# A change to a kernel

A Trainium2 kernel in Tile. Each change is traced through the code before it is run; then its result is given, and at the end why.

## The inputs

From the reference program:

~~~python
D_MODEL = 1024
BATCH = 1
SEQ = 512
DEPTH = 2
N_A_LAYERS = DEPTH // 2
N_B_LAYERS = DEPTH - N_A_LAYERS
LRU_WIDTH = D_MODEL * 3 // 2
LRU_BLOCKS = 16
LRU_BLOCK_W = LRU_WIDTH // LRU_BLOCKS
CONV_WIDTH = 4
LRU_C = 8.0
N_Q_HEADS = 16
N_KV_HEADS = 2
GROUP = N_Q_HEADS // N_KV_HEADS
HEAD_DIM = 64
ATT_WIDTH = N_Q_HEADS * HEAD_DIM
WINDOW = 128
BLOCK = 128
EPS = 1e-6
DEPTH_2 = 1
H_NSA = 4
H_DIL = 6
H_SB = 6
DIL_PAIRS = ((128, 1), (512, 4), (2048, 16))
N_DIL_GROUPS = len(DIL_PAIRS)
H_PER_DIL = H_DIL // N_DIL_GROUPS
CMP_LEN = 32
CMP_STRIDE = 16
CMP_HIDDEN = 128
SEL_BLOCK = 64
SEL_TOPK = 16
WIN_NSA = 512
Q_BLOCK = 128
D_FF = 4 * D_MODEL
N_SOFTMAX_HEADS = H_NSA + H_DIL
RMS_EPS = 1e-6
NEG_INF = -1e30
FORCE_BONUS = 1e4
NSA_Q_W = H_NSA * HEAD_DIM
NSA_KV_W = 6 * HEAD_DIM
NSA_GATE_W = 3 * H_NSA
DIL_W = 3 * H_DIL * HEAD_DIM
SB_W = 3 * H_SB * HEAD_DIM
D_PROJ = NSA_Q_W + NSA_KV_W + NSA_GATE_W + DIL_W + SB_W
D_CAT = (H_NSA + H_PER_DIL + H_SB) * HEAD_DIM
def setup_inputs(seed=0):
    out = dict(first_inputs(seed))
    for name, value in second_inputs(seed + 1).items():
        if name != "x":
            out[name + "_2"] = value
    return out
def setup_inputs(seed=0):
    import zlib
    import numpy as np
    out = dict(_drawn_inputs(seed))
    spreads = {}
    factors = {'a_norm_g': 4.885,
     'a_gate_r_b': 8.0,
     'a_gate_i_b': 8.0,
     'kv_norm_g': 8.0,
     'k_norm_g': 8.0,
     'b_norm_g': 8.0,
     'q_norm_g': 8.0,
     'sinks': 27.627,
     'norm_mix_2': 18.774,
     'norm_mlp_2': 27.88,
     'qk_gain_nsa_2': 40.587,
     'qk_gain_dil_2': 53.004,
     'cmp_pe_2': 24.816}
    for name, (base, spread) in spreads.items():
        noise = np.random.default_rng([zlib.crc32(name.encode()), seed]).standard_normal(out[name].shape)
        drawn = base * np.exp(spread * noise) if base else spread * noise
        out[name] = jnp.asarray(drawn.astype(out[name].dtype))
    for name, factor in factors.items():
        out[name] = (out[name] * factor).astype(out[name].dtype)
    return out
~~~

## The kernel

This version passes the check below. Parts that the changes do not touch are left out, as marked.

~~~python
from contextlib import ExitStack
from itertools import cycle
import numpy as np
import concourse.bass as bass
import concourse.tile as tile
from concourse import mybir
F32 = mybir.dt.float32
F32R = mybir.dt.float32r
I32 = mybir.dt.int32
AF = mybir.ActivationFunctionType
OP = mybir.AluOpType
AX = mybir.AxisListType
P = 128
S = 512
D = 1024
KT = D // P
NB = S // P
EPS = 1e-6
FAR = 1e32
BIG = 3e38
SL_B = [float(np.float32(2.0 ** (-8.0 * (h + 1) / 16))) for h in range(16)]
SL_2 = [float(np.float32(2.0 ** (-8.0 * (i + 1) / 10))) for i in range(10)]
SL_DIL = SL_2[:6]
SL_NSA = SL_2[6:]
LN2_HI = 0.693359375
LN2_LO = -2.12194440e-4
ORDER = mybir.DependencyInfo(mybir.DependencyClass.NoSync, mybir.DependencyReason.DATA)
HI = 0
POOL_FROM = (0, 0)
YS = 4
RL, HB, WD, ZB, SP_ = 3, 14, 8, 8, 12
POOL_S = [(), (), (), (0, 1, 2, 3)]
POOL_D = [(1, 3), (1, 3), (1, 3), (1, 3)]
NI = 0
WB = 6
A8, C4, RW, PB, YB = 4, 5, 5, 6, 3
R = [1.0, 6.0, 0.713, 4.0, 4.0, 6.0, 4.0, 2.0, 2.4, 4.0, 0.65, 4.0]
class Program:
    def __init__(self, ctx, tc, d):
        self.ctx, self.tc, self.nc, self.d = ctx, tc, tc.nc, d
        pool = lambda name, bufs: ctx.enter_context(tc.tile_pool(name=name, bufs=bufs))
        self.const = pool("const", 1)
        self.xp = pool("xres", 1)
        self.xh = pool("xhl", 2)
        self.wr = pool("wraw", 2)
        self.ws = pool("wsplit", WB)
        self.sm = pool("small", 40)
        self.psum = ctx.enter_context(tc.tile_pool(name="psum", bufs=1, space=bass.MemoryType.PSUM))
        self.flip = 0
        self.role = {}
    def phase(self, name, **roles):
        ph = ExitStack()
        self.tp = ph.enter_context(self.tc.tile_pool(name=name, bufs=1))
        self.roles(**roles)
        return ph
    def roles(self, **roles):
        for k, v in roles.items():
            self.role[k] = self.role[v] if v in self.role else cycle(v)
    def ps(self, role):
        tag = "b" + next(self.role[role])
        return self.psum.tile([P, 512], F32, name="ps_" + role, tag=tag, bufs=1)
    def small(self, n, name="c"):
        if name in ("nry", "r64", "rh"):
            return self.sm.tile([P, 8], F32, name=name, tag=name, bufs=2)[:, :n]
        if name in ("cms", "cry", "crt"):
            return self.sm.tile([P, 8], F32, name=name, tag=name, bufs=1)[:, :n]
        if name[:2] in ("ms", "hr", "nr", "nv"):
            return self.sm.tile([P, 32], F32, name=name, tag="sd", bufs=6)[:, :n]
        w = 8 if n <= 8 else 32
        return self.sm.tile([P, w], F32, name=name, tag=f"s{w}", bufs=30 if w == 8 else 4)[:, :n]
    def tmp(self, shape, tag, bufs, dt=F32, name=None):
        return self.tp.tile(shape, dt, name=name or tag, tag=tag, bufs=bufs)
    def nat(self, shape=(P, 512), dt=F32):
        return self.tmp(list(shape), "nat", self.nats, dt)
    def evac(self, out, in_):
        self.flip ^= 1
        if self.flip:
            self.nc.scalar.activation(out, in_, AF.Copy)
        else:
            self.nc.vector.tensor_copy(out, in_)
    def split(self, hi, lo, src, pool=False):
        self.nc.scalar.activation(hi, src, AF.Copy)
        self.low(lo, src, hi, pool)
    def low(self, lo, src, hi, pool):
        eng = self.nc.gpsimd if pool else self.nc.vector
        eng.tensor_tensor(lo, src, hi.bitcast(F32), OP.subtract)
    def rsqrt(self, v, n, name="rs"):
        nc = self.nc
        y = self.small(n, name + "y")
        t = self.small(n, name + "t")
        nc.vector.tensor_scalar(y.bitcast(I32), v.bitcast(I32), -0.5, 1597463007.0, OP.mult, OP.add)
        for _ in range(3):
            nc.vector.scalar_tensor_tensor(t, y, -0.5, y, OP.mult, OP.mult)
            nc.vector.tensor_tensor(t, t, v, OP.mult)
            nc.vector.scalar_tensor_tensor(y, t, 1.5, y, OP.add, OP.mult)
        return y
    def wchunk(self, src, n, kper, per, gains=None):
        nc = self.nc
        raw = self.wr.tile([P, 1024], F32, name="raw", tag="raw")
        nc.sync.dma_start(raw[:, :kper * n], src)
        out = []
        for k0 in range(0, kper, per):
            ks = range(k0, min(k0 + per, kper))
            m = len(ks) * n
            hi = self.ws.tile([P, 512], F32R, name="whi", tag="whi")[:, :m]
            lo = self.ws.tile([P, 512], F32R, name="wlo", tag="wlo")[:, :m]
            src_ = raw[:, k0 * n:k0 * n + m]
            nc.scalar.activation(hi, src_, AF.Copy)
            self.low(lo, src_, hi, self.pool_low)
            out.append((ks, hi.rearrange("p (k n) -> p k n", n=n), lo.rearrange("p (k n) -> p k n", n=n)))
        return out
    def linear(self, src, kt, n, xs, token_major, banks, kper=2):
        nc = self.nc
        nb = NB if token_major else n // P
        for c in range(kt // kper):
            for ks, hi, lo in self.wchunk(src[c], n, kper, 2 if n <= 256 else 1):
                for b in range(nb):
                    if c == 0 and ks[0] == 0:
                        banks.append(self.ps("d"))
                    for j in range(len(ks)):
                        k = c * kper + ks[j]
                        xhi, xlo = xs(k)
                        first, last = k == 0, k == kt - 1
                        m = slice(b * P, (b + 1) * P)
                        if token_major:
                            out = banks[b][:, :n]
                            nc.tensor.matmul(out, lhsT=xhi[:, m], rhs=hi[:, j], start=first, stop=False)
                            nc.tensor.matmul(out, lhsT=xhi[:, m], rhs=lo[:, j], start=False, stop=False)
                            nc.tensor.matmul(out, lhsT=xlo[:, m], rhs=hi[:, j], start=False, stop=last)
                        else:
                            nc.tensor.matmul(banks[b], lhsT=hi[:, j, m], rhs=xhi, start=first, stop=False)
                            nc.tensor.matmul(banks[b], lhsT=hi[:, j, m], rhs=xlo, start=False, stop=False)
                            nc.tensor.matmul(banks[b], lhsT=lo[:, j, m], rhs=xhi, start=False, stop=last)
                    yield
    def linear2(self, src, xs, outs, cls=False):
        nc = self.nc
        banks = []
        for c in range(2):
            for ks, hi, lo in self.wchunk(src[c], 256, 4, 2):
                for b in range(NB):
# ... lines 141 to 144 left out
                    for j in range(2):
                        k = 4 * c + ks[j]
                        xhi, xlo = xs(k)
                        for i, (a_, b_) in enumerate(((xhi, hi), (xhi, lo), (xlo, hi))):
                            mm = nc.tensor.matmul(out, lhsT=a_[:, t], rhs=b_[:, j], start=k == 0 and i == 0 and b % 2 == 0,
                                                  stop=k == KT - 1 and i == 2 and b % 2 == 1)
                            if k == 0 and i == 0:
                                if b % 2 == 0:
                                    opener = mm.ins
                                else:
                                    self.tc.add_manual_dep(mm.ins, opener.name, ORDER, reason="opens the bank")
                    yield
        outs += [banks[b // 2][:, b % 2 * 256:b % 2 * 256 + 256] for b in range(NB)]
    def run(self, *gens):
        for _ in self.mix(*gens):
            pass
    def mix(self, *gens):
        live = [list(g) + [0.0] if isinstance(g, tuple) else [g, 1.0, 0.0] for g in gens]
        while live:
            for item in list(live):
                item[2] += item[1]
                while item[2] >= 1.0 - 1e-9:
                    item[2] -= 1.0
                    try:
                        next(item[0])
                    except StopIteration:
                        live.remove(item)
                        break
            yield
    def setup(self):
        nc, d, const = self.nc, self.d, self.const
        t = lambda name, shape, dt=F32: const.tile(shape, dt, name=name)
        self.x = [self.xp.tile([P, S], F32, name=f"x{k}") for k in range(KT)]
        self.gains = t("gains", [P, 5, KT])
        self.ident = t("ident", [P, P])
        self.apar = t("apar", [P, 8, 12])
        self.ones = t("ones", [P, 1])
        self.fac = t("fac", [P, 32])
        nc.scalar.dma_start(self.gains, d["gains"])
        nc.vector.memset(self.ones, 1.0)
        self.load_x = True
    def warm(self):
        nc = self.nc
        z = self.tmp([P, 512], "tmp", 6)
        nc.vector.memset(z, 0.0)
        ps = self.ps("d")
        for i in range(4):
            nc.tensor.matmul(ps, lhsT=z[:, :P], rhs=z, start=i == 0, stop=i == 3)
    def prep(self, gain):
        self.x2 = [None, None]
        self.ready = {}
        self.x_gain = gain
    def early(self, n):
        for k in range(n):
            self.xs(k)
            yield
    def xs(self, k):
        nc = self.nc
        if k not in self.ready:
            if self.x2[k // 4] is None:
                self.x2[k // 4] = self.xh.tile([P, 4, 2, S], F32R, name="xhl", tag="xhl")
# ... lines 206 to 215 left out
        return self.ready[k]
    def stats(self, bank, sq_tile, rows=True, cls=False):
        nc = self.nc
        acc = []
# ... lines 220 to 250 left out
    def add_residual(self, banks, m0):
        for j, b in enumerate(banks):
            self.nc.vector.tensor_tensor(self.x[m0 + j], b, self.x[m0 + j], OP.add)
    def lam_const(self):
# ... lines 255 to 257 left out
        c = lambda name: self.const.tile([P, n], F32, name=name)
        z, q, r, p, w, u = (c(f"lam{i}") for i in range(6))
        qi = self.const.tile([P, n], I32, name="lamqi")
# ... lines 261 to 293 left out
    def layer_a(self):
        nc, d = self.nc, self.d
        self.pool_low = False
        with self.phase("a", d="012345", t="67"):
# ... lines 298 to 329 left out
            def gate(g):
                gt = []
                yield from self.linear(d["a_w_in"][2 * g + 1], KT, 384, self.xs, False, gt)
                out = []
                for j in range(3):
                    gn = tmp()
                    nc.vector.tensor_tensor(gn, gt[j], self.rb, OP.mult)
                    gg = t("gg", 6)
                    nc.scalar.activation(gg, gn, AF.Tanh, scale=0.5)
                    nc.vector.scalar_tensor_tensor(gg, gg, 1.0, gn, OP.add, OP.mult)
                    out.append(gg)
                st[g].append(out)
            def recur(g):
# ... lines 343 to 369 left out
                if g == 3:
                    y.append(self.xh.tile([P, 4, 2, S], F32R, name="y3", tag="xhl"))
# ... lines 372 to 413 left out
    def urgent(self):
        return self.tc.high_priority(HI)
    def take(self, banks, n):
        out = []
        with self.urgent():
            for t in range(NB):
                r = self.tmp([P, 256], "raw", self.raws) if n <= 256 else self.nat()
                self.evac(r[:, :n], banks[t][:, :n])
                out.append(r)
        return out
    def flip_in(self, src, n, role="t"):
        ps = self.ps(role)
        for i in range(n):
            self.nc.tensor.transpose(ps[:, i * P:(i + 1) * P], src(i), self.ident)
        return ps
    def stack(self, src, heads, dst, ts):
        src = src.rearrange("p (h e) -> p h e", h=heads)
        for h0 in range(0, heads, 4):
            s = self.tmp([P, 4, 2, 64], self.stk, self.stks, F32R, "stk")
            self.split(s[:, :, 0], s[:, :, 1], src[:, h0:h0 + 4], True)
            yield
            ps = self.flip_in(lambda i: s[:, i].rearrange("p c e -> p (c e)").bitcast(F32), 4)
            self.evac(dst[:, h0:h0 + 4, ts], ps.rearrange("p (h t) -> p h t", h=4))
        yield
    def double(self, src, heads, dst, ts):
        nc = self.nc
        s = self.tmp([P, heads, 2, 2, 64], self.stk, self.stks, F32R, "stk")
        v = src.unsqueeze(2).to_broadcast([P, heads, 2, 64])
        self.split(s[:, :, 0], s[:, :, 1], v)
        yield
        ps = self.flip_in(lambda i: s[:, i // 2, i % 2].rearrange("p u e -> p (u e)").bitcast(F32), 2 * heads)
        self.evac(dst[:, :, :, ts], ps[:, :2 * heads * P].rearrange("p (h c t) -> p h c t", h=heads, c=2))
        yield
    def softmax(self, p, sc, tab, slope, neg, den):
        nc = self.nc
        nc.vector.tensor_tensor_reduce(p, sc, tab, slope, BIG, OP.add, OP.min, neg)
        nc.scalar.activation(p, p, AF.Exp, bias=neg, scale=-1.0, accum_out=den)
    def acc(self, group, out, lhsT, rhs, last=False):
        mm = self.nc.tensor.matmul(out, lhsT=lhsT, rhs=rhs, start=not group, stop=last)
        for m in group if last else group[:1]:
            self.tc.add_manual_dep(mm.ins, m.name, ORDER, reason="one group per bank")
        group.append(mm.ins)
    def ptile(self):
        return self.tmp([P, self.pw], "p", self.pbs)
    def turned2(self, blocks):
        n = len(blocks) * P
        ps = self.flip_in(lambda i: blocks[i], len(blocks), "s")
        hi, lo = self.tmp([P, 512], "pt", 4, F32R, "pth"), self.tmp([P, 512], "pt", 4, F32R, "ptl")
        self.split(hi[:, :n], lo[:, :n], ps[:, :n])
        return hi, lo
    def vsplit(self, dst, src, heads, scale):
        v = src.rearrange("p (h e) -> p h e", h=heads)
        self.nc.scalar.activation(dst[:, :, 0:64], v, AF.Copy, scale=scale)
        self.nc.vector.scalar_tensor_tensor(dst[:, :, 64:128], v, scale, dst[:, :, 0:64].bitcast(F32), OP.mult, OP.subtract)
    def fold(self, out, o, n, j):
        if n == 512:
            for c in (0, 256):
                self.fold(out[:, c:c + 256], o[:, c:c + 256], 256, j)
            return
        a_, b_ = slice(64 * j, 64 * j + 64), slice(64 - 64 * j, 128 - 64 * j)
        t = self.tmp([P, 256], "fold", 2)
        tv = t if len(o.shape) == 2 else t.rearrange("p (a q) -> p a q", a=o.shape[1])
        ov = out if len(o.shape) == 2 else out.rearrange("p (a q) -> p a q", a=o.shape[1])
        self.nc.scalar.activation(tv[a_], o[b_], AF.Copy)
        self.nc.vector.tensor_tensor(ov[a_], o[a_], tv[a_], OP.add)
    def pipeline(self, units):
        depth = max(len(u) for u in units)
        for i in range(len(units) + depth - 1):
            for j in range(depth):
                if 0 <= i - j < len(units) and j < len(units[i - j]):
                    units[i - j][j]()
            yield
    @staticmethod
    def idle(n):
        for _ in range(n):
            yield
    @staticmethod
    def seq(*gs):
        for g in gs:
            yield from g
# ... lines 494 to 502 left out
            def consts():
                yield from self.idle(3)
                nc.sync.dma_start(self.rows, d["rows"].partition_broadcast(P))
                nc.sync.dma_start(self.fac, d["fac"])
                nc.sync.dma_start(near, d["near"])
                yield from self.idle(6)
                nc.vector.tensor_scalar(nsink, self.rows[:, 512:528], -1.0, None, OP.mult)
                nc.vector.tensor_tensor(gqk, self.rows[:, 0:64], self.rows[:, 64:128], OP.mult)
                yield from self.idle(5)
                nc.vector.tensor_scalar(self.rb, self.rb, 0.5, None, OP.mult)
# ... lines 513 to 517 left out
            def q_chunk(c, half):
                banks = []
                yield from self.linear2(d["b_w_q"][2 * c + half], self.xs, banks)
                if half == 0:
                    q[c] = big("q").rearrange("p a b s -> p (a b) s")
                raws = self.take(banks, 256)
                banks.clear()
                yield
                self.head_norm(raws, 4, self.fac[:, 8 * c + 4 * half:8 * c + 4 * half + 4])
                yield
                for t in range(NB):
                    yield from self.stack(raws[t], 4, q[c][:, 4 * half:4 * half + 4], slice(t * P, (t + 1) * P))
# ... lines 530 to 532 left out
                def xk(k):
                    t = x2[k // 4]
                    if k not in done:
                        done[k] = t[:, k % 4, 0], t[:, k % 4, 1]
                        g = self.gains[:, 1, k:k + 1]
                        nc.scalar.activation(done[k][0], self.x[k], AF.Copy, scale=g)
                        nc.vector.scalar_tensor_tensor(done[k][1], self.x[k], g, done[k][0].bitcast(F32), OP.mult, OP.subtract)
                    return done[k]
# ... lines 541 to 568 left out
            def attend(c):
                y[c] = big("y")
                units = []
                for hp in range(4):
                    ctx = {}
                    for b in range(NB):
                        units.append(unit(c, hp, b, ctx))
                yield from self.pipeline(units)
# ... lines 577 to 600 left out
                def s1b():
                    p, den = u["p"], u["den"]
                    nc.vector.reciprocal(den, den)
                    if c == 1 and (hp, b) >= POOL_FROM:
                        nc.gpsimd.tensor_tensor(p[:, :, :n], p[:, :, :n], den.unsqueeze(2).to_broadcast([P, 2, n]), OP.mult)
                        return
                    for j in range(2):
                        nc.vector.tensor_scalar(p[:, j, :n], p[:, j, :n], den[:, j:j + 1], None, OP.mult)
                def s2():
                    u["pt"] = self.turned2([u["p"][:, j, i * P:(i + 1) * P] for i in range(nk) for j in range(2)])
# ... lines 611 to 627 left out
                def s4():
                    if b == NB - 1 and (c, hp) in ready:
                        finish()
                    elif b == NB - 1:
                        late[c, hp] = finish
                def finish():
                    g = gate[c, hp]
                    nc.vector.tensor_tensor(g, g, ctx["y"], OP.mult)
                    self.split(y[c][:, hp, 0], y[c][:, hp, 1], g, True)
# ... lines 637 to 655 left out
    def switch(self, order):
        self.roles(d=order)
        return
        yield
    @staticmethod
    def head(gen, n):
        for _ in range(n):
            try:
                next(gen)
            except StopIteration:
                return
            yield
    def mixers(self):
        nc, d = self.nc, self.d
        self.pool_low, self.nats, self.pbs, self.stks, self.raws, self.pw, self.stk = True, 3, PB, 3, RW, 512, "nat"
        with self.phase("c", d="01", s="234", t="5", o="67"):
# ... lines 672 to 704 left out
            def stick_chunk(p):
                banks = []
                yield from self.linear(d["w_sqk"][p], KT, 256, self.xs, False, banks, kper=4)
                dst = tk["s", p] = qkt("sqk") if p else first
                for i in range(2):
                    r = self.nat()
                    nc.vector.tensor_tensor(r, banks[i], self.rb, OP.mult)
                    self.split(dst[:, i, 0], dst[:, i, 1], r, True)
                    yield
# ... lines 714 to 736 left out
            def v_chunk(g, dsts, off=0):
                banks = []
                yield from self.linear2(d["w_g"][g], self.xs, banks, cls=off > 0)
                tiles = dsts()
                for b in range(NB):
                    for i in range(2):
                        self.vsplit(tiles[i][:, b], banks[b][:, i * P:i * P + P], 2, self.rstd[:, off + b:off + b + 1])
                    yield
            def stick_v():
                for i in (1, 2):
                    vst[i] = c4("vst", [P, NB, 2, P])
                return vst[1], vst[2]
            def dil_v():
                for i in ("d1", "d2"):
                    vst[i] = c4("vd", [P, NB, 2, P])
                return vst["d1"], vst["d2"]
            def q_chunk():
                banks = []
                yield from self.linear2(d["w_g"][0], self.xs, banks)
                tk["nq"] = a8("nq", [P, 4, S])
                raws = self.take(banks, 256)
                banks.clear()
                yield
                self.head_norm(raws, 4, self.fac[:, 16:20])
                yield
                for b in range(NB):
                    yield from self.stack(raws[b], 4, tk["nq"], slice(b * P, (b + 1) * P))
# ... lines 764 to 779 left out
            def dil_chunk(g, name, gains, fac, off):
# ... lines 781 to 788 left out
                for b in range(NB):
# ... lines 790 to 795 left out
                    yield
            def scores(out, q, k, rows, qs, ks):
                for i, (a_, b_) in enumerate(((0, 0), (0, 1), (1, 0))):
                    nc.tensor.matmul(out, lhsT=q[rows, a_, qs], rhs=k[rows, b_, ks], start=i == 0, stop=i == 2)
            def stick(p):
                ctx = {}
                return [stick_unit(p, j, bp, ctx) for j in range(2) for bp in range(2)]
# ... lines 803 to 806 left out
                    def f():
                        b = 2 * bp + k
                        n = (b + 1) * P
                        sc = self.ps("s")
                        qk = tk["s", pr]
                        scores(sc[:, :n], qk[:, 0], qk[:, 1], rows, slice(b * P, n), slice(0, n))
                        beta, fail = self.ptile(), self.ptile()
                        nc.scalar.activation(fail[:, :n], sc[:, :n], AF.Sigmoid, scale=-0.125)
                        nc.scalar.activation(beta[:, :n], sc[:, :n], AF.Sigmoid, scale=0.125)
                        nc.gpsimd.tensor_tensor(beta[:, b * P:n], beta[:, b * P:n], tri, OP.mult)
                        nc.vector.tensor_tensor_scan(fail[:, :n][:, ::-1], fail[:, :n][:, ::-1],
                                                     scanm[:, 512 - n:][:, ::-1], 1.0, OP.mult, OP.max)
                        nc.vector.tensor_tensor(beta[:, :n - 1], beta[:, :n - 1], fail[:, 1:n], OP.mult)
                        u["p"].append(beta)
                    return f
                def s2():
                    blk = lambda k, i: u["p"][k][:, i * P:(i + 1) * P]
                    for i0 in range(0, 2 * bp + 2, 2):
                        ii = [i for i in (i0, i0 + 1) if i <= 2 * bp + 1]
                        u["pt"].append(self.turned2([blk(k, i) for i in ii for k in range(2) if k or i <= 2 * bp]))
# ... lines 827 to 844 left out
            def compress():
                for c in range(2):
# ... lines 847 to 856 left out
                    for part in range(4):
# ... lines 858 to 860 left out
                        r1 = raw1.rearrange("p (l n) -> p l n", n=P)
                        self.split(both[:, :, 0], both[:, :, 1], r1, True)
                        for j in range(4):
                            l = part * 4 + j
# ... lines 865 to 881 left out
                    ps = self.ps("k")
                    nc.tensor.matmul(ps[:, 0:64], lhsT=h4.rearrange("p a n -> p (a n)"), rhs=w2[:, c], start=True, stop=True)
                    if c == 1:
                        nc.vector.tensor_copy(vc[:, 0:64], ps[:, 0:64])
# ... lines 886 to 896 left out
                    s = [self.tmp([P, 2, 64], "tiny", 4, F32R, "kn") for _ in range(2)]
                    self.split(s[0], s[1], kn.unsqueeze(1).to_broadcast([P, 2, 64]), True)
                    pt = self.flip_in(lambda i: s[i].rearrange("p u e -> p (u e)").bitcast(F32), 2, "k")
                    self.evac(kc, pt[:, :256].rearrange("p (c t) -> p c t", c=2)[:, :, 0:32])
                    yield
            def cmp_unit(b):
                u = {}
                b4 = lambda v: v.unsqueeze(2).to_broadcast([P, 4, 32])
                def s1():
                    sc = self.ps("s")
                    for h in range(4):
                        for i in range(2):
                            nc.tensor.matmul(sc[:, 32 * h:32 * h + 32], lhsT=tk["nq"][:, h, b * P:(b + 1) * P], rhs=kc[:, i],
                                             start=i == 0, stop=i == 1)
                    s = u["s"] = tiny([P, 4, 32])
                    ng, dn, cf = self.small(4, "cng"), self.small(4, "cdn"), self.small(4, "ccf")
                    nc.vector.tensor_tensor(s, sc[:, :P].rearrange("p (h n) -> p h n", h=4),
                                            ctab[:, b].unsqueeze(1).to_broadcast([P, 4, 32]), OP.add)
                    nc.vector.tensor_tensor(s, s, b4(self.fac[:, 28:32]), OP.mult)
                    nc.vector.tensor_reduce(ng, s, AX.X, OP.min)
                    nc.vector.tensor_scalar(ng, ng, 1e29, None, OP.min)
                    nc.vector.tensor_tensor(s, s, b4(ng), OP.subtract)
                    nc.scalar.activation(s, s, AF.Exp, scale=-1.0)
                    nc.vector.tensor_reduce(dn, s, AX.X, OP.add)
                    nc.vector.tensor_scalar(dn, dn, 1e-30, None, OP.max)
                    nc.vector.reciprocal(cf, dn)
                    nc.vector.tensor_tensor(cf, cf, g12[:, b].rearrange("p (h c) -> p h c", h=4)[:, :, 0], OP.mult)
                    nc.vector.tensor_tensor(s, s, b4(cf), OP.mult)
                def s2():
                    ps = self.flip_in(lambda i: u["s"].rearrange("p h n -> p (h n)"), 1, "s")
                    nc.vector.tensor_tensor(ct[:, b], ps[:, :P].unsqueeze(1).to_broadcast([P, 2, P]),
                                            hsel.unsqueeze(2).to_broadcast([P, 2, P]), OP.mult)
                return [s1, s2]
            def nsa(pr):
                ctx = {}
                return [nsa_unit(pr, b, r, ctx) for b in range(NB) for r in range(2)]
            def nsa_unit(pr, b, r, ctx):
                n = (b + 1) * P
                u = {"p": [], "pt": []}
                def s1():
                    den, neg = self.small(2, "den"), self.small(2, "neg")
                    scs = [self.ps("s") for _ in range(2)]
                    for j in range(2):
                        for i in range(2):
                            nc.tensor.matmul(scs[j][:, :n], lhsT=tk["nq"][:, 2 * pr + j, b * P:n], rhs=tk["nk"][:, r, i, :n],
                                             start=i == 0, stop=i == 1)
                    for j in range(2):
                        p = self.ptile()
                        self.softmax(p[:, :n], scs[j][:, :n], cons[:, 512 - n:512], SL_NSA[2 * pr + j], neg[:, j:j + 1], den[:, j:j + 1])
                        u["p"].append(p)
                    u["den"] = den
                def s2():
                    den = u["den"]
                    nc.vector.reciprocal(den, den)
                    c = 6 * pr + 1 + r
                    nc.vector.tensor_tensor(den, den, g12[:, b, c:c + 4:3], OP.mult)
                    for j in range(2):
                        p = u["p"][j]
                        nc.gpsimd.tensor_tensor(p[:, :n], p[:, :n], den[:, j:j + 1].to_broadcast([P, n]), OP.mult)
                def s3():
                    for i0 in range(0, b + 1, 2):
                        u["pt"].append(self.turned2([u["p"][j][:, i * P:(i + 1) * P] for i in range(i0, min(i0 + 2, b + 1)) for j in range(2)]))
                def s4():
# ... lines 960 to 972 left out
                    if b == 1:
                        ctx["y"] = self.tmp([P, S], "y", YB)
                    ov = o.rearrange("p (b j q) -> p b j q", b=2, j=2)
                    half = ctx["y"][:, (b // 2) * 256:(b // 2) * 256 + 256]
                    for j in range(2):
                        self.fold(half, ov[:, :, j], 256, j)
                    if b == NB - 1:
                        cat[pr] = c4("cat", [P, 2, S], tag="cat")
                        self.split(cat[pr][:, 0], cat[pr][:, 1], ctx["y"], True)
                return [s1, s2, s3, s4]
            def dil_head(h, ctx):
                rows = slice(64 * h, 64 * h + 64)
                p0, p12 = [], []
                st = {}
                def near(bp):
                    def f():
                        if bp == 0:
                            st["n0"], st["d0"] = self.small(4, "n0"), self.small(4, "d0")
                            st["n1"], st["d1"] = self.small(8, "n1"), self.small(8, "d1")
                        sc = self.ps("s")
                        p = self.ptile()
                        for k in range(2):
                            b = 2 * bp + k
                            n = min(b + 1, 2) * P
                            scores(sc[:, 256 * k:256 * k + n], tk["dn"][:, 0], tk["dn"][:, 1], rows, slice(b * P, (b + 1) * P),
                                   slice((b + 1) * P - n, (b + 1) * P))
                        for k in range(2):
                            b = 2 * bp + k
                            n = min(b + 1, 2) * P
                            self.softmax(p[:, 256 * k:256 * k + n], sc[:, 256 * k:256 * k + n], cons[:, 768 - n:768],
                                         SL_DIL[h], st["n0"][:, b:b + 1], st["d0"][:, b:b + 1])
                        p0.append(p)
                    return f
                def far(g):
                    def f():
                        sc = self.ps("s")
                        p = self.ptile()
                        for c in range(4):
                            s = slice(c * P, (c + 1) * P)
                            scores(sc[:, s], tk["dq"][:, g], tk["dk"][:, g], rows, s, s)
                        for c in range(4):
                            s = slice(c * P, (c + 1) * P)
                            at = slice(4 * g + c, 4 * g + c + 1)
                            self.softmax(p[:, s], sc[:, s], cons[:, 768 + P * g:896 + P * g], SL_DIL[2 + 2 * g + h],
                                         st["n1"][:, at], st["d1"][:, at])
                        p12.append(p)
                    return f
                def merge():
                    v = nc.vector
                    g2 = lambda a: a.rearrange("p (g c) -> p g c", g=2)
                    over = lambda a: a.unsqueeze(1).to_broadcast([P, 2, 4])
                    n1, d1, n0, d0 = st["n1"], st["d1"], st["n0"], st["d0"]
                    m1, w1 = self.small(4, "m1"), self.small(8, "w1")
                    v.tensor_tensor(m1, n1[:, 0:4], n1[:, 4:8], OP.min)
                    v.tensor_tensor(g2(w1), g2(n1), over(m1), OP.subtract)
# ... lines 1028 to 1052 left out
                    for c in range(4):
                        nc.tensor.matmul(ps[:, 4 * c:4 * c + 4], lhsT=pick[1][:, c * P:(c + 1) * P], rhs=w0[:, 4:8], start=True, stop=True)
                    fb = self.small(16, "fb").rearrange("p (c b) -> p c b", c=4)
                    fc = self.small(4, "fc")
# ... lines 1057 to 1073 left out
                def diag(b):
                    return p0[b // 2][:, b % 2 * 256 + (P if b else 0):][:, :P]
                def prev(b):
                    return p0[b // 2][:, b % 2 * 256:b % 2 * 256 + P]
                def pv0(half):
                    def f():
                        if half == 0:
                            ctx["o"], ctx["g"] = self.ps("o"), []
                        blocks = []
                        for i in (half, half + 2):
                            blocks += [diag(i)] + ([prev(i + 1)] if i < 3 else [])
                        pt = self.turned2(blocks)
                        for k in range(2):
                            i = half + 2 * k
                            w = 256 if i < 3 else P
                            for e in range(2):
                                self.acc(ctx["g"], ctx["o"][:, i * P:i * P + w], vst["d0"][:, i, h], pt[e][:, 256 * k:256 * k + w],
                                         half + k + e == 3)
                        if half == 0:
                            return
                        if h == 0:
                            ctx["y"] = self.tmp([P, S], "y", YB)
                        self.fold(ctx["y"], ctx["o"], 512, h)
                        ctx["o"], ctx["g"] = self.ps("o"), []
                    return f
                def pv12(g):
                    def f():
                        pt = self.turned2([p12[g][:, c * P:(c + 1) * P] for c in range(4)])
                        for c in range(4):
                            for e in range(2):
                                self.acc(ctx["g"], ctx["o"][:, c * P:(c + 1) * P], vst["d1" if g == 0 else "d2"][:, c, h],
                                         pt[e][:, c * P:(c + 1) * P], g == 1 and c == 3 and e == 1)
                        if g == 1:
                            o = ctx["o"].rearrange("p (c n) -> p n c", c=4)
                            y = ctx["y"].rearrange("p (n c) -> p n c", c=4)
                            t = self.tmp([P, S], "y", YB).rearrange("p (n c) -> p n c", c=4)
                            other = slice(64 - 64 * h, 128 - 64 * h)
                            nc.scalar.activation(t[rows], o[other], AF.Copy)
                            nc.vector.tensor_tensor(y[rows], y[rows], o[rows], OP.add)
                            nc.gpsimd.tensor_tensor(y[rows], y[rows], t[rows], OP.add)
                            if h == 1:
                                tk["y", 3] = ctx["y"]
                    return f
                return [near(0), near(1), far(0), far(1)], [merge, scale], [pv0(0), pv0(1), pv12(0), pv12(1)]
            def dil():
                pk = self.tmp([P, 1032], "wct", 1, name="pick")
                pick[:] = [pk[:, :512], pk[:, 512:1024]]
                for i in range(2):
                    nc.sync.dma_start(pick[i], d["pick"][i])
                ctx = {}
                a_, b_ = dil_head(0, ctx), dil_head(1, ctx)
                for f in a_[0] + a_[1]:
                    f()
                    yield
                for f, g in zip(a_[2], b_[0]):
                    f()
                    g()
                    yield
                for f in b_[1] + b_[2]:
                    f()
                    yield
            pick = []
            nsa_q, nsa_k, raw, cmp = q_chunk(), k_chunk(), raw_chunk(), compress()
            svs, dvs = v_chunk(5, stick_v), v_chunk(6, dil_v, 4)
            ds = [dil_chunk(2, "dn", 2, self.fac[:, 20:24], 0), dil_chunk(3, "dq", 0, self.fac[:, 24:28], 4), dil_chunk(4, "dk", 4, None, 4)]
            ss = [stick_chunk(p) for p in range(3)]
            h = lambda g: self.head(g, 16)
            self.run(self.head(ss[0], 8), self.stats("t", lambda: self.ptile()[:, :S], cls=True), consts())
            self.roles(d="2346")
            self.run(self.head(raw, 32), ss[0])
            next(raw)
            self.roles(d="01", o="6", k="7")
            att = self.pipeline(stick(0))
            self.run(self.seq(h(nsa_q), h(nsa_k)), (att, R[4]), (self.seq(raw, self.mix(cmp, self.seq(self.idle(NI), nsa_q))), R[5]))
            self.run(att)
            self.roles(o="67")
            ct = self.tmp([P, 1032], "wct", 1, name="ct")[:, :1024].rearrange("p (b j q) -> p b j q", b=NB, j=2)
            un = nsa(0)
            att = self.pipeline(un[:2] + [cmp_unit(b) for b in range(NB)] + un[2:] + nsa(1))
            self.run(self.seq(h(ds[0]), h(ds[1]), h(dvs)),
                     (self.seq(raw, self.mix(cmp, self.seq(nsa_q, nsa_k)), self.mix((att, R[6]), self.seq(ds[0], ds[1]))), R[7]))
            self.run(att)
            self.run(h(ds[2]), dvs)
            att = self.seq(ds[2], dil())
            self.run(self.seq(self.head(ss[1], 8), h(svs), self.head(ss[2], 8)), (self.mix((att, R[8]), self.seq(self.idle(6), ss[1], svs)), R[9]))
            self.run(att)
            late = self.xh.tile([P, 4, 2, S], F32R, name="late", tag="xhl")
            self.split(late[:, 0, 0], late[:, 0, 1], tk["y", 0], True)
            parts = lambda k: cat[k] if k < 2 else late[:, k - 2]
            ys = lambda k: (parts(k)[:, 0], parts(k)[:, 1])
            att = self.seq(ss[2], self.pipeline(stick(1) + stick(2)))
            self.run(self.seq(*(self.out_part(d["w_out_2"][j][0:1], ys, j) for j in range(4))), (att, R[10]))
            self.run(att)
            for i, k in enumerate((3, 1, 2)):
                self.split(late[:, i + 1, 0], late[:, i + 1, 1], tk["y", k], True)
            self.roles(d="01234567")
            for j in range(4):
                if j == 2:
                    self.prep(self.gains[:, 4])
                self.run(self.out_part(d["w_out_2"][j][1:2], lambda k: ys(3 + k), j), (self.early(4) if j > 1 else self.idle(0), 1.0))
    def out_part(self, src, xs, j):
        banks = []
        yield from self.linear(src, 3, 256, xs, False, banks, kper=3)
        self.add_residual(banks, 2 * j)
        yield
    def mlp(self):
        nc, d = self.nc, self.d
        self.pool_low = False
        half = lambda n: slice(256 * n, 256 * n + 256)
        with self.phase("m", d="0123", t="7", e="4567"):
            t = lambda name, bufs: self.tmp([P, S], name, bufs)
            sums = [[t(f"v{n}{i}", 1) for i in range(2)] for n in range(7)]
            r2 = self.tmp([P, NB], "r2", 1)
            hs = {}
            v = nc.vector.tensor_tensor
            def up(g):
                banks = []
                yield from self.linear(d["w_up"][g], KT, 512, self.xs, False, banks)
                for j in range(4):
                    r = t("relu", RL)
                    hs[g, j] = t("hs", HB)
                    nc.scalar.activation(r, banks[j], AF.Relu)
                    nc.vector.scalar_tensor_tensor(hs[g, j], banks[j], 0.0, r, OP.max, OP.mult)
            def turned(n, h):
                ps = self.ps("d")
                for j in range(4):
                    nc.tensor.transpose(ps[:, j * P:(j + 1) * P], self.x[4 * h + j][:, n * P:(n + 1) * P], self.ident)
                return ps
            def down(c):
# ... lines 1203 to 1220 left out
                for n, (s, m, fs, fm) in enumerate(steps):
                    bank = [self.ps("e") for _ in range(2)]
                    ops = []
                    for p in range(4):
# ... lines 1225 to 1228 left out
                        sh, sl = (self.tmp([P, 256], "sp", SP_, F32R, n_) for n_ in ("sph", "spl"))
                        self.split(sh, sl, s[p], p in POOL_S[c])
                        wh, wl = (self.ws.tile([P, 512], F32R, name=n_, tag=n_) for n_ in ("whi", "wlo"))
                        self.split(wh, wl, m[p], p in POOL_D[c])
                        ops.append(((sh, wh), (sh, wl), (sl, wh)))
                        if c < 3 or n < 6:
# ... lines 1235 to 1244 left out
            def product(bank, ops, p, i):
                for k, (x_, y_) in enumerate(ops[0]):
                    nc.tensor.matmul(bank, lhsT=x_[:, i * P:(i + 1) * P], rhs=y_, start=p == 0 and k == 0, stop=p == 3 and k == 2)
            def collect(c, n, i, bank, s):
# ... lines 1249 to 1255 left out
                def finish(acc, part, tok, col, more=None):
                    r = r2[:, 2 * tok + i:2 * tok + i + 1]
                    v(acc, acc, part, OP.add)
                    nc.vector.scalar_tensor_tensor(acc, acc, r, turned(2 * tok + i, col), OP.mult, OP.add)
                    if more is not None:
                        nc.vector.scalar_tensor_tensor(acc, more, r, acc, OP.mult, OP.add)
                    nc.sync.dma_start(d["out"][2 * tok + i][:, col], acc)
# ... lines 1263 to 1274 left out
                elif n == 6:
                    finish(x4, q, 1, 0, bank)
            stats = self.stats("t", lambda: t("relu", RL), False)
            self.run(up(0), stats)
            nc.vector.tensor_tensor(r2, self.rstd[:, :NB], self.rstd[:, :NB], OP.mult)
            self.roles(d="4567")
            self.run(up(1))
            self.roles(d="0123")
            for c in range(4):
                dn = down(c)
                if c < 3:
                    self.run(up(2 * c + 2))
                self.run(self.head(dn, 20))
                if c < 3:
                    self.run(up(2 * c + 3))
                self.run(dn)
def program(tc, d):
    with ExitStack() as ctx:
        p = Program(ctx, tc, d)
        p.setup()
        p.layer_a()
        p.layer_b()
        p.mixers()
        p.mlp()
def wide(w, groups, kper=2):
    kt = w.shape[0] // P
    out = []
    for cols in groups:
        g = w[:, cols].reshape(kt // kper, kper, P, len(cols)).transpose(0, 2, 1, 3)
        out.append(g.reshape(kt // kper, P, kper * len(cols)))
    return np.ascontiguousarray(np.stack(out))
def arrange(i):
# ... lines 1307 to 1312 left out
    d["apar"] = np.ascontiguousarray(np.stack(
        [cols(v) for v in (*i["a_conv_w"][0], i["a_conv_b"][0], i["a_gate_r_b"][0], i["a_gate_i_b"][0], i["a_lambda"][0])], 1))
    d["rows"] = np.concatenate([i["k_norm_g"], i["q_norm_g"][0], *i["qk_gain_nsa_2"][0], *i["qk_gain_dil_2"][0], i["sinks"][0]])
    groups = []
    for g in range(4):
        groups += [r(384 * g, 384 * g + 384), r(1536 + 384 * g, 1920 + 384 * g)]
    d["a_w_in"] = wide(i["a_w_in"][0], groups)
    bd = np.zeros((2, 4, P, 7, P), np.float32)
    pairs = [(0, 0), (1, 0), (0, 1), (1, 1), (2, 1), (1, 2), (2, 2)]
    for t, name in enumerate(("a_gate_r_w", "a_gate_i_w")):
        for g in range(4):
            full = np.zeros((384, 384), np.float32)
            for j in range(4):
                full[96 * j:96 * j + 96, 96 * j:96 * j + 96] = i[name][0, 4 * g + j]
            for n, (k, m) in enumerate(pairs):
                bd[t, g, :, n] = full[P * k:P * k + P, P * m:P * m + P]
    d["a_bd"] = bd.reshape(2, 4, P, 7 * P)
    halves = [r(0, 512), r(512, 1024)]
    d["a_w_out"] = wide(i["a_w_out"][0], halves)
    d["w_kv"] = wide(i["w_kv"], [r(0, 256)], 4)[0]
    w = wide(i["b_w_in"][0], [r(256 * j, 256 * j + 256) for j in range(8)], 4)
    d["b_w_q"], d["b_w_g"] = w[:4], w[4:]
    d["b_w_out"] = wide(i["b_w_out"][0], [r(256 * j, 256 * j + 256) for j in range(4)], 4)
    w = i["w_in_2"][0]
    kv, gt, dl, st = 256, 640, 652, 1804
    h = lambda j: r(kv + 64 * j, kv + 64 * j + 64)
    dil = lambda j: r(dl + P * j, dl + P * j + P)
    stk = lambda j: r(st + P * j, st + P * j + P)
    d["w_sqk"] = wide(w, [stk(j) + stk(3 + j) for j in range(3)], 4)
    d["w_g1"] = wide(w, [h(0) + h(1) + stk(6) + dil(6) + r(gt, gt + 12)])[0]
    d["w_g"] = wide(w, [r(0, 256), h(2) + h(4) + h(3) + h(5), dil(0) + dil(3), dil(1) + dil(2), dil(4) + dil(5),
                        stk(7) + stk(8), dil(7) + dil(8)], 4)
    rows = r(0, 256) + r(384, 512) + r(256, 384) + r(512, 768)
    d["w_out_2"] = wide(i["w_out_2"][0][rows], [r(256 * j, 256 * j + 256) for j in range(4)], 3)
    d["cmp_pe"] = np.ascontiguousarray(i["cmp_pe_2"][0].reshape(2, 16, P).transpose(2, 0, 1))
    d["cmp_w1"] = np.ascontiguousarray(
        i["cmp_w1_2"][0].reshape(2, 4, 4, P, P).transpose(0, 1, 3, 2, 4).reshape(2, 4, P, 512))
    d["cmp_w2"] = np.ascontiguousarray(i["cmp_w2_2"][0].transpose(1, 0, 2))
    d["w_up"] = wide(i["w_up_2"][0], [r(512 * j, 512 * j + 512) for j in range(8)])
    wd = i["w_down_2"][0].reshape(4, 2, 2, 2, P, 2, 512)
    d["w_down"] = np.ascontiguousarray(wd.transpose(0, 5, 2, 1, 4, 3, 6)).reshape(4, 4, 2, P, 2, 512)
    d.update(constants())
    return d
def constants():
    f = np.float32
    q = np.arange(P)[:, None]
    c = {"ident": np.eye(P, dtype=f)}
    dist = q + P - np.arange(256)[None]
    near = lambda ok: np.where(ok, dist, FAR).astype(f)
    c["near"] = near((dist >= 0) & (dist < P))
    full = q + 384 - np.arange(512)[None]
    cls = 4 * (q - np.arange(P)[None])
# ... lines 1365 to 1378 left out
def build(d):
    import concourse.bacc as bacc
    nc = bacc.Bacc("TRN2", target_bir_lowering=False, num_devices=1)
    aps = {n: nc.dram_tensor(n, a.shape, mybir.dt.from_np(a.dtype), kind="ExternalInput").ap() for n, a in d.items()}
    aps["out"] = nc.dram_tensor("out", (NB, P, 2, 512), F32, kind="ExternalOutput").ap()
    with tile.TileContext(nc, schedule_with_timeline_sim=True) as tc:
        program(tc, aps)
    return nc
def kernel(**inputs):
    from concourse.bass_utils import run_bass_kernel_spmd
    d = arrange({k: np.asarray(v) for k, v in inputs.items()})
    nc = build(d)
    res = run_bass_kernel_spmd(nc, [d], core_ids=[0])
    out = res.results[0]["out"]
    return np.ascontiguousarray(out.reshape(1, S, D))
~~~

## The check

Each version is built for the chip and then run in the instruction-level simulator with its race detector on. The run must end, and the outputs must be finite and agree with the reference within bounds. A version can fail by a data race, a semaphore race, a deadlock, NaN or inf, wrong values, a read of memory that it has not written, or a refusal by the build. The simulator fills memory that was never written with NaN and refuses most reads of bytes that still belong to an earlier tile. Tile gives a tile its slot at its first write; tiles of one tag take their slots in the order in which the code first writes them, while other ready work may be reordered; a deadlock over slots is found when the kernel is built. The race detector takes semaphore waits and drains, with what follows from them, as order. Queue order serves between TensorE's matmuls and transposes, except in the row-tile case below; on another engine it does not order a compute instruction's write after an earlier compute instruction's read, whatever the distance. It also counts as data races, when nothing orders them, two engines on one PSUM bank and 32-partition quadrant, reads included; two matmuls from different row tiles of one tiling mode into one bank and quadrant; and two Pool instructions in which different Q7 cores both read or both write the same 16 partitions, the cores being counted from each operand's start partition. A wait on an engine's compute instruction covers its earlier compute instructions. Most reads of SBUF or PSUM bytes last written under another tensor's name are refused, padding included.

## Change 1, to the kernel above

~~~diff
--- before.py
+++ after.py
@@ -28,13 +28,14 @@
 HI = 0
 POOL_FROM = (0, 0)
 YS = 4
+DP = 4
 RL, HB, WD, ZB, SP_ = 3, 14, 8, 8, 12
 POOL_S = [(), (), (), (0, 1, 2, 3)]
 POOL_D = [(1, 3), (1, 3), (1, 3), (1, 3)]
 NI = 0
 WB = 6
-A8, C4, RW, PB, YB = 4, 5, 5, 6, 3
-R = [1.0, 6.0, 0.713, 4.0, 4.0, 6.0, 4.0, 2.0, 2.4, 4.0, 0.65, 4.0]
+A8, C4, RW, PB, YB = 4, 5, 4, 4, 4
+R = [1.0, 6.0, 0.713, 4.0, 4.0, 6.0, 4.0, 2.0, 2.4, 4.0, 2.0, 1.0]
 class Program:
     def __init__(self, ctx, tc, d):
         self.ctx, self.tc, self.nc, self.d = ctx, tc, tc.nc, d
@@ -990,7 +991,7 @@
                             st["n0"], st["d0"] = self.small(4, "n0"), self.small(4, "d0")
                             st["n1"], st["d1"] = self.small(8, "n1"), self.small(8, "d1")
                         sc = self.ps("s")
-                        p = self.ptile()
+                        p = self.tmp([P, 512], "dp", DP)
                         for k in range(2):
                             b = 2 * bp + k
                             n = min(b + 1, 2) * P
@@ -1006,7 +1007,7 @@
                 def far(g):
                     def f():
                         sc = self.ps("s")
-                        p = self.ptile()
+                        p = self.tmp([P, 512], "dp", DP)
                         for c in range(4):
                             s = slice(c * P, (c + 1) * P)
                             scores(sc[:, s], tk["dq"][:, g], tk["dk"][:, g], rows, s, s)
@@ -1144,36 +1145,38 @@
             next(raw)
             self.roles(d="01", o="6", k="7")
             att = self.pipeline(stick(0))
-            self.run(self.seq(h(nsa_q), h(nsa_k)), (att, R[4]), (self.seq(raw, self.mix(cmp, self.seq(self.idle(NI), nsa_q))), R[5]))
+            self.run(self.seq(h(nsa_q), h(nsa_k), self.head(ss[1], 8)),
+                     (att, R[4]), (self.seq(raw, self.mix(cmp, self.seq(nsa_q, nsa_k))), R[5]))
             self.run(att)
             self.roles(o="67")
             ct = self.tmp([P, 1032], "wct", 1, name="ct")[:, :1024].rearrange("p (b j q) -> p b j q", b=NB, j=2)
             un = nsa(0)
             att = self.pipeline(un[:2] + [cmp_unit(b) for b in range(NB)] + un[2:] + nsa(1))
-            self.run(self.seq(h(ds[0]), h(ds[1]), h(dvs)),
-                     (self.seq(raw, self.mix(cmp, self.seq(nsa_q, nsa_k)), self.mix((att, R[6]), self.seq(ds[0], ds[1]))), R[7]))
+            self.run(self.seq(h(svs), h(ds[0]), h(ds[1])),
+                     (self.seq(raw, self.mix(cmp, self.seq(nsa_q, nsa_k)), self.mix((att, R[6]), self.seq(ss[1], svs, ds[0]))), R[7]))
             self.run(att)
-            self.run(h(ds[2]), dvs)
-            att = self.seq(ds[2], dil())
-            self.run(self.seq(self.head(ss[1], 8), h(svs), self.head(ss[2], 8)), (self.mix((att, R[8]), self.seq(self.idle(6), ss[1], svs)), R[9]))
+            att = self.pipeline(stick(1))
+            self.run(self.seq(h(ds[2]), h(dvs), self.head(ss[2], 8)), (self.mix((att, R[8]), self.seq(svs, ds[0], ds[1], ds[2], dvs, ss[2])), R[9]))
             self.run(att)
             late = self.xh.tile([P, 4, 2, S], F32R, name="late", tag="xhl")
-            self.split(late[:, 0, 0], late[:, 0, 1], tk["y", 0], True)
             parts = lambda k: cat[k] if k < 2 else late[:, k - 2]
             ys = lambda k: (parts(k)[:, 0], parts(k)[:, 1])
-            att = self.seq(ss[2], self.pipeline(stick(1) + stick(2)))
-            self.run(self.seq(*(self.out_part(d["w_out_2"][j][0:1], ys, j) for j in range(4))), (att, R[10]))
+            put = lambda i, k: self.split(late[:, i, 0], late[:, i, 1], tk["y", k], True)
+            att = self.mix(self.seq(ds[2], dvs, dil()), (self.seq(ss[2], self.pipeline(stick(2))), R[11]))
+            put(0, 0)
+            put(1, 1)
+            self.run(self.seq(*(self.out_part(d["w_out_2"][j][0:2], 4, ys, j) for j in range(4))), (att, R[10]))
             self.run(att)
-            for i, k in enumerate((3, 1, 2)):
-                self.split(late[:, i + 1, 0], late[:, i + 1, 1], tk["y", k], True)
+            put(2, 2)
+            put(3, 3)
             self.roles(d="01234567")
             for j in range(4):
                 if j == 2:
                     self.prep(self.gains[:, 4])
-                self.run(self.out_part(d["w_out_2"][j][1:2], lambda k: ys(3 + k), j), (self.early(4) if j > 1 else self.idle(0), 1.0))
-    def out_part(self, src, xs, j):
+                self.run(self.out_part(d["w_out_2"][j][2:3], 2, lambda k: ys(4 + k), j), (self.early(4) if j > 1 else self.idle(0), 1.0))
+    def out_part(self, src, kt, xs, j):
         banks = []
-        yield from self.linear(src, 3, 256, xs, False, banks, kper=3)
+        yield from self.linear(src, kt, 256, xs, False, banks)
         self.add_residual(banks, 2 * j)
         yield
     def mlp(self):
@@ -1342,8 +1345,8 @@
     d["w_g1"] = wide(w, [h(0) + h(1) + stk(6) + dil(6) + r(gt, gt + 12)])[0]
     d["w_g"] = wide(w, [r(0, 256), h(2) + h(4) + h(3) + h(5), dil(0) + dil(3), dil(1) + dil(2), dil(4) + dil(5),
                         stk(7) + stk(8), dil(7) + dil(8)], 4)
-    rows = r(0, 256) + r(384, 512) + r(256, 384) + r(512, 768)
-    d["w_out_2"] = wide(i["w_out_2"][0][rows], [r(256 * j, 256 * j + 256) for j in range(4)], 3)
+    rows = r(0, 256) + r(384, 768) + r(256, 384)
+    d["w_out_2"] = wide(i["w_out_2"][0][rows], [r(256 * j, 256 * j + 256) for j in range(4)])
     d["cmp_pe"] = np.ascontiguousarray(i["cmp_pe_2"][0].reshape(2, 16, P).transpose(2, 0, 1))
     d["cmp_w1"] = np.ascontiguousarray(
         i["cmp_w1_2"][0].reshape(2, 4, 4, P, P).transpose(0, 1, 3, 2, 4).reshape(2, 4, P, 512))
~~~

### Trace

1. Hunks in order.
- Constants: new `DP = 4`; `RW` 5→4 (tag "raw"), `PB` 6→4 (tag "p"), `YB` 3→4 (tag "y"); `R[10]` 0.65→2.0, `R[11]` 4.0→1.0.
- `near`: p moves from tag "p" to new tag "dp", [P,512] fp32, 4 slots.
- `far`: same move.
- Schedule: ss[1] and svs move earlier; stick(1) runs before dil; dil() is mixed with stick(2); `late` is filled by `put`; out_part takes kt 4, then 2; PSUM roles d="01", s="234", t="5", o="67".
- `out_part`: kper falls from 3 to the default 2.
- `arrange`: new row order of w_out_2, kper 2.

2. Does phase "c" still fit SBUF? Each slot of the changed tags is 2 KiB per partition at most. "dp" adds 4×2048 = 8192, "y" adds 2048, "p" drops 2×2048 = 4096, "raw" ([P,256] fp32) drops 1024. Net +5120 bytes. The other tags are sized in left-out lines, so the total cannot be formed. The growth is not offset, and refusal stays open.

3. Output projection layout. `wide(..., kper=2)` of 768 rows gives 3 chunks of [P,512]. `[0:2]` with kt=4 and `[2:3]` with kt=2 match `range(kt // kper)`. Rows: k0,k1 = 0..255 (cat[0], cat[1]); k2..k4 = 384..767; k5 = 256..383. The old order placed 384..511 at late 0 = y0, 256..383 at y3, 512..767 at y1, y2. New: late 0..3 = y0, y1, y2, y3, read as ys(2..5). Rows 384..511→y0, 512..639→y1, 640..767→y2, 256..383→y3. The mapping agrees.

4. Tag "y" with 4 slots. y0 now lives until `put(0, 0)` after stick(1). Allocation order: y0, nsa(0) y, nsa(1) y, y1. The nsa tiles end at their `self.split(cat[pr]...)`. After put(0), put(1) both y0 and y1 are free. Then dil's ctx["y"], its temp `t`, y2: three live at most. The count holds.

5. Tag "p" with 4 slots in the pipelines. `pipeline` at step i emits stage 0 of unit i before later stages of older units. For nsa: step 0, s1(u0) takes 2 tiles; step 1, s1(u1) takes 2 more; step 2, s1(u2) takes 2 more, and only afterwards s3(u0) reads u0's tiles through `turned2`. Six tiles are open in code order, which explains the old PB = 6. With 4 slots the softmax writes of u2 need s3(u0) done.

6. Can s3(u0) run ahead of s1(u2)? Other ready work may be reordered, but tiles of one tag are first written in code order. The first nsa(0) list has cmp units inserted after two units, so take un[2], un[3], un[4] as u0, u1, u2. s1 takes two "s" banks, s3 takes one per `turned2` from the same cycle "234". At the step of s1(u2): banks X and X+1 are allocated as score banks under tags bX, bX+1 (bufs=1). Their release needs the `tensor_tensor_reduce(p, sc, ...)` reads, which write new "p" tiles. Then s2(u1) takes no bank, and s3(u0) allocates X+2 for its first `turned2`, and X again for a second.

7. Real numbers. un index = 2b + r. un[2], un[3]: b=1; un[4], un[5]: b=2; un[6], un[7]: b=3. s3 loops `range(0, b + 1, 2)`: one `turned2` for b≤1, two for b≥2. Step with s1(un[4]), s3(un[2]): open p tiles are un[2] (2), un[3] (2). un[4] waits for un[2]'s. s3(un[2]) uses X+2 only; its earlier holder is from the previous step and needs no slot of un[4]. It runs, frees both tiles, un[4] proceeds. Likewise s1(un[5]) with s3(un[3]).

8. Step with s1(un[6]), s2(un[5]), s3(un[4]), b=2 for un[4]. The four "p" slots hold un[4]'s two and un[5]'s two. s1(un[6]) allocates banks X, X+1, then needs two p slots. s3(un[4]): i0=0 takes X+2 and reads blocks 0,1 of both p tiles; i0=2 takes bank X and reads block 2 of both `u["p"][j]`. That tile of tag bX is written after un[6]'s `scs[0]` in code order, so it waits for `scs[0]` to be released. `scs[0]` is released after its softmax, which needs a free p slot. Both un[4] tiles are released only after the i0=2 transposes.

9. Could un[5]'s tiles free a slot instead? They are released by s3(un[5]) in the next step, also b=2. That step starts the cycle at X+1 (four allocations later: X, X+1, X+2, X): s1(un[7]) takes X+1, X+2, then s3(un[5]) takes X, X+1. Those tiles stand behind the blocked tag-bX tile and behind un[6]'s `scs[1]` on X+1. No slot frees.

10. Does another user of role "s" shift the cycle within a step? A pipeline step is emitted without a yield between units. s4(un[3]) comes after s3 in the step; its first lines are left out. The mixed generators ss[1], svs, ds[0] use "d" and, through `flip_in`, "t" between steps. The four allocations of step 8 are consecutive, so the fourth reuses the first bank for any X. With 6 slots un[6] found two free tiles, consistent with the passing constant. The cmp units use `tiny`, not `ptile`, and have left the pipeline. The cycle is closed: p slot → s3(un[4]) second transpose → bank X → softmax(un[6], j=0) → p slot.

11. stick(0), emitted earlier, also uses "p": each s1 half takes beta and fail, and keeps beta. The stage list of stick_unit is left out, so whether 4 slots suffice there is not decided; a shortage would be the same kind of fault.

12. Remaining places. "dp": head 0 holds four tiles; `zip(a_[2], b_[0])` calls pv0(0) then head 1's near(0), while both p0 tiles live until pv0(1) (diag(1), prev(2) read p0[0], p0[1]). near(0) holds one "s" bank waiting; pv0(1) takes another bank; with stick(2) mixed on the same three banks and on o="67" a further slot cycle is possible. "raw" with 4 slots: `take` needs 4 per chunk; chunks overlap, which only waits. `late` takes an "xhl" slot after ss[2]'s matmuls have been emitted in `head(ss[2], 8)`; the ds[2] and dvs heads precede it. Lifetimes under a8 and c4 changed, with sizes left out.

13. Weighing. The slot cycle of steps 8 to 10 follows from printed lines and holds on every schedule; it is found at build. An SBUF refusal from +5120 bytes is possible and could come first, but the total is unknown. Data layout closes in step 3. The forecast is a deadlock over "p" slots and the "s" banks, reported when the kernel is built.

Verdict before the run: it deadlocks (chance of passing: 5 in 100).

### Result

The version deadlocked.

~~~text
DeadlockException: Deadlock detected!
Tile late_7930 (needed by I-7931, InstActivation from kernel.py::83) is waiting for a slot of tag 'xhl' of pool 'xhl' (bufs=2); all of that tag's slots are held by xhl_4820, xhl_5032.
Tile pick_7948 (needed by I-7949, InstDMACopy from kernel.py::1123) is waiting for a slot of tag 'wct' of pool 'c' (bufs=1); all of that tag's slots are held by ct_6125.
Tile ps_s_6439 (needed by I-6440, InstMatmult from kernel.py::428) is waiting for a slot of tag 'b4' of pool 'psum' (bufs=1); all of that tag's slots are held by ps_s_6414.
Tile ps_s_6460 (needed by I-6462, InstMatmult from kernel.py::942) is waiting for a slot of tag 'b2' of pool 'psum' (bufs=1); all of that tag's slots are held by ps_s_6415.
Tile p_6420 (needed by I-6421, InstCustomDveAnt from kernel.py::450) is waiting for a slot of tag 'p' (without tag= or offset=, a tile's tag is its name) of pool 'c' (bufs=4); all of that tag's slots are held by p_6362, p_6365, p_6389, p_6392.
Tile ps_s_6514 (needed by I-6516, InstMatmult from kernel.py::942) is waiting for a slot of tag 'b3' of pool 'psum' (bufs=1); all of that tag's slots are held by ps_s_6461.
Tile ps_t_7534 (needed by I-7535, InstMatmult from kernel.py::428) is waiting for a slot of tag 'b5' of pool 'psum' (bufs=1); all of that tag's slots are held by ps_t_7529.
Tile dq_7528 (needed by I-7532, InstActivation from kernel.py::83) is waiting for a slot of tag 'a8' of pool 'c' (bufs=4); all of that tag's slots are held by dn_7150, nk_5965, nq_5769, sqk_6247.
Tile raw_7652 (needed by I-7653, InstActivation from kernel.py::79) is waiting for a slot of tag 'raw' (without tag= or offset=, a tile's tag is its name) of pool 'c' (bufs=4); all of that tag's slots are held by raw_7345, raw_7347, raw_7349, raw_7650.
Tile ps_d_7725 (needed by I-7726, InstMatmult from kernel.py::150) is waiting for a slot of tag 'b0' of pool 'psum' (bufs=1); all of that tag's slots are held by ps_d_7303.
[cut]
~~~

## Trying a fix

Steps 8 to 10 found it: p_6420 waits on p_6362, p_6365, p_6389, p_6392; ps_s_6460 and ps_s_6439 stand behind banks b2 and b4. PB = 4 lacks one slot. A fifth also serves stick. YB = 3 pays its space.

~~~diff
--- before.py
+++ after.py
@@ -35,5 +35,5 @@
 NI = 0
 WB = 6
-A8, C4, RW, PB, YB = 4, 5, 4, 4, 4
+A8, C4, RW, PB, YB = 4, 5, 4, 5, 3
 R = [1.0, 6.0, 0.713, 4.0, 4.0, 6.0, 4.0, 2.0, 2.4, 4.0, 2.0, 1.0]
 class Program:
~~~

With five slots the first softmax of each nsa unit finishes and frees bank X, which the second turned2 needs; the blocked second softmax holds only X+1. Three "y" tiles cover y0, y1 and one nsa tile, later y2, dil's y and its temporary. The space stays that of the failing version. Left-out lines, the unknown SBUF total and the mix of dil with stick(2) on shared banks may hide a second fault. Chance of passing: 70 in 100.

The patched version passed the check.

The run confirms that five "p" slots with `YB = 3` end the deadlock and that the pools fit; the patched version was not run on a chip. The patch removes the slot cycle and gives up half of the cut in `PB` and the fourth "y" slot. No run shows whether five "p" slots would also have fitted with the fourth "y" slot kept. "A fifth also serves stick" guessed at left-out stages: stick(0) got through with four slots.

## Why change 1 failed

The deciding rule is Tile's, as the check's text gives it: tiles of one tag are first written in the order in which the code writes them. A slot is free again only after its tile's last access, here its last reader. Before the change, `PB = 6` held all six tiles that `self.pipeline` opens in code order, so no nsa softmax that held a bank of `s="234"` had to wait for a "p" slot whose last reader comes later in the code. The a8, raw, xhl, wct and b0 waits likely follow from the same stop.

On a chip. The build stops while the instructions are being ordered, so no program exists and nothing reaches a chip.

The trace in hindsight. Step 8 decided it, with steps 9 and 10 closing the escapes; the message shows the same tags.

The runs settle step 2: the printed message reports a deadlock and no space refusal, and the patched version builds with the same net +5120 bytes (8192 − 2048 − 1024). They settle step 11 for stick(0), which got through with 4 slots, the waiting p tile being a softmax output. Step 12's possible "dp" cycle is absent from the patched version, which keeps `DP = 4` and `RW` 4. Step 5 counts six open tiles rightly, but six is not the least number of slots that works: five suffice in the patched version, because the wait of the second softmax holds only bank X+1. Steps 2, 10, 11 and 12 leaned on left-out lines.

To carry over. When the slot count of a tag used in a software pipeline is lowered, walk each kind of step in which a newer unit must wait for a slot of an older one; here steps 7 and 8 open equally many tiles, and only the second transpose of step 8 closes the cycle. Check whether the older unit's last reader needs a PSUM bank, or any other slot, that the newer unit holds while it waits.
